# A change to a kernel

A Trainium2 kernel in raw Bass for eight cores. Each change is traced through the code before it is run; then its result is given, and at the end why.

## The inputs

From the reference program:

~~~python
D_MODEL = 2048
BATCH = 4
SEQ = 2048
DEPTH = 1
PLE_DIM = 256
EPS = 1e-6
NEG = -1e30
POOL_WIDTH = D_MODEL // 2
POOL_WINDOWS = (2, 4, 8, 16)
POOL_GROUPS = len(POOL_WINDOWS)
POOL_GROUP_DIM = POOL_WIDTH // POOL_GROUPS
HEAD_DIM = 128
N_HEADS = (D_MODEL // 2) // HEAD_DIM
N_KV_GROUPS = 2
HEADS_PER_GROUP = N_HEADS // N_KV_GROUPS
NSA_WIDTH = N_HEADS * HEAD_DIM
KV_WIDTH = N_KV_GROUPS * HEAD_DIM
N_BRANCH = 3
IN_WIDTH = POOL_WIDTH + NSA_WIDTH + 6 * KV_WIDTH + N_HEADS * N_BRANCH
ATTN_SCALE = HEAD_DIM ** -0.5
CMP_BLOCK = 32
CMP_STRIDE = 16
CMP_HIDDEN = 128
SEL_BLOCK = 64
N_SELECT = 16
SEL_QCHUNK = 32
WINDOW = 512
WIN_QBLOCK = 128
ROPE_THETA = 500000.0
ROPE_DIM = HEAD_DIM // 4
D_FF = -(-8 * D_MODEL // (3 * 256)) * 256
kernel_name = "hymba_pool_nsa_swiglu_ple"
def setup_inputs(seed: int = 0) -> dict:
    key = jax.random.key(seed)
    ks = jax.random.split(key, 24)
    f32 = jnp.float32
    L = DEPTH
    def nrm(k, shape, scale):
        return jax.random.normal(k, shape, f32) * scale
    def gain(k, shape):
        return 1.0 + 0.02 * jax.random.normal(k, shape, f32)
    return {
        'x': jax.random.normal(ks[0], (BATCH, SEQ, D_MODEL), f32),
        'p': jax.random.normal(ks[1], (DEPTH, BATCH, SEQ, PLE_DIM), f32),
        'in_norm_g': gain(ks[2], (L, D_MODEL)),
        'w_in': nrm(ks[3], (L, D_MODEL, IN_WIDTH), D_MODEL ** -0.5),
        'pool_w': nrm(ks[4], (L, POOL_GROUPS, POOL_GROUP_DIM, POOL_GROUP_DIM), POOL_GROUP_DIM ** -0.5),
        'pool_scale': gain(ks[5], (L, POOL_WIDTH)),
        'cmp_k_pe': nrm(ks[6], (L, CMP_BLOCK, HEAD_DIM), 0.02),
        'cmp_k_w1': nrm(ks[7], (L, CMP_BLOCK * HEAD_DIM, CMP_HIDDEN), (CMP_BLOCK * HEAD_DIM) ** -0.5),
        'cmp_k_w2': nrm(ks[8], (L, CMP_HIDDEN, HEAD_DIM), CMP_HIDDEN ** -0.5),
        'cmp_v_pe': nrm(ks[9], (L, CMP_BLOCK, HEAD_DIM), 0.02),
        'cmp_v_w1': nrm(ks[10], (L, CMP_BLOCK * HEAD_DIM, CMP_HIDDEN), (CMP_BLOCK * HEAD_DIM) ** -0.5),
        'cmp_v_w2': nrm(ks[11], (L, CMP_HIDDEN, HEAD_DIM), CMP_HIDDEN ** -0.5),
        'w_out': nrm(ks[12], (L, D_MODEL, D_MODEL), D_MODEL ** -0.5),
        'ffn_norm_g': gain(ks[13], (L, D_MODEL)),
        'w_gate': nrm(ks[14], (L, D_MODEL, D_FF), D_MODEL ** -0.5),
        'w_up': nrm(ks[15], (L, D_MODEL, D_FF), D_MODEL ** -0.5),
        'w_down': nrm(ks[16], (L, D_FF, D_MODEL), D_FF ** -0.5),
        'ple_norm_g': gain(ks[17], (L, D_MODEL)),
        'w_ple_gate': nrm(ks[18], (L, D_MODEL, D_MODEL), D_MODEL ** -0.5),
        'w_ple_proj': nrm(ks[19], (L, PLE_DIM, D_MODEL), PLE_DIM ** -0.5),
        'final_norm_g': gain(ks[20], (D_MODEL,)),
    }
~~~

## The kernel

This version passes the check below. Parts that the changes do not touch are left out, as marked.

~~~python
import numpy as np
from contextlib import ExitStack
import concourse.bass as bass
import concourse.mybir as mybir
from concourse.bass_utils import run_bass_kernel_spmd
F32 = mybir.dt.float32
BF16 = mybir.dt.bfloat16
AF = mybir.ActivationFunctionType
ALU = mybir.AluOpType
BIG = 1.0e30
SCALE = 128.0 ** -0.5
ARENA_BYTES = 212000
X_ORDER = [0, 1, 4, 6, 12, 2, 3, 5, 7, 13, 14, 15, 8, 9, 10, 11]
NQ_FF = [(0, 12), (12, 22), (22, 34), (34, 44)]
class Signal:
    def __init__(self, sem, counts, counted):
        self.sem = sem
        self.counts = counts
        self.counted = counted
        self.n = 0
    def up(self, point):
        self.n += 1
        self.counts[point] = self.n
        return self.sem, 1
    def landed(self, point):
        self.n += 16
        self.counts[point] = self.n
        return self.sem, 16
    def at(self, point):
        return self.sem, self.counts[point] if self.counted else 1
class Arena:
    def __init__(self, nc, nbytes):
        self.nbytes = nbytes
        self.t = nc.alloc_sbuf_tensor("arena", [128, nbytes // 4], F32)
# ... lines 35 to 51 left out
    def __init__(self, arena, start, end, name=""):
        self.a = arena
        self.p = start
        self.end = end
        self.name = name
    def take(self, shape, dtype=F32, parts=128):
        n = int(np.prod(shape)) * (2 if dtype == BF16 else 4)
        n = (n + 31) // 32 * 32
        off = self.p
        self.p += n
        assert self.p <= self.end, ("carver overflow", self.name, self.p, self.end)
        return self.a.view(off, shape, dtype, parts)
def plan_projection():
    plan = []
# ... lines 66 to 69 left out
    def bank(group, b=None):
        if b is None:
            b = turn[0] % 5
            turn[0] += 1
        before = tenant.get(b)
        tenant[b] = group
        return b, before
    def outer(kind, lts, banks, dcs):
        plan.append(("mm", kind, tuple(lts), tuple(banks), tuple(dcs)))
    def ev_a(kind, lt, b):
        sl = None
        if kind != 1:
            sl = stages[0] % 2
            stages[0] += 1
        plan.append(("eva", kind, lt, b, sl, stages[0] - 1))
        return sl, stages[0] - 1
    def ev_b(kind, lt, sl, nth):
        if kind != 1:
            plan.append(("evb", kind, lt, sl, nth))
    def step(new=None):
        done = None
        if begun:
            kind, lt, b = begun.pop(0)
            done = (kind, lt) + ev_a(kind, lt, b)
        if moved:
            ev_b(*moved.pop(0))
        if done is not None:
            moved.append(done)
        if new is not None:
            begun.append(new)
    def proj(kind, lt, extra=()):
        b, before = bank((kind, lt))
        outer(kind, (lt,), ((b, before),), range(16))
        step((kind, lt, b))
        plan.extend(extra)
    t4 = (0, 1, 2, 3)
    b0 = [bank((0, lt), lt) for lt in t4]
# ... lines 107 to 127 left out
    def prep(ch, j):
        if ch < 4 and (ch, j) not in prepared:
            prepared.add((ch, j))
            return [("prep", ch, j)]
        return []
    for ch in (1, 2, 3):
        lts = [4 * ch + i for i in range(4)]
        banks = [bank((0, lt)) for lt in lts]
        for j in range(8):
            plan.extend(prep(ch, j))
            if ch == 1 and j < 2:
                ev_b(*e[2 + j])
# ... lines 140 to 146 left out
        plan.append(("stat1", ch))
        begun.extend((0, lt, bb[0]) for lt, bb in zip(lts, banks))
        step()
        outer(1, lts[0:1], (b,), range(6, 16))
        step((1, lts[0], b[0]))
        plan.extend(prep(ch + 1, 0))
        spread = {2: ([("diag", 0)], [("bcast", 0), ("diag", 1)], [("bcast", 1)]),
                  3: ([("diag", 2)], [("bcast", 2), ("diag", 3)], [("bcast", 3)])}.get(ch, ([], [], []))
        proj(1, lts[1], spread[0])
        plan.extend(prep(ch + 1, 1))
        proj(1, lts[2], prep(ch + 1, 2) + spread[1])
        step()
# ... lines 159 to 168 left out
        b, before = bank((5, i))
# ... lines 170 to 177 left out
FRATE = 80.0 / 150.0
AHEAD = 3
def plan_attention():
    steps = []
    extra = []
    for oi in range(16):
# ... lines 184 to 187 left out
        at = {}
        if oi + 1 < 16:
# ... lines 190 to 192 left out
            for k, f in enumerate(nxt):
                at.setdefault((0, min(6, 3 + ot), min(6, 3 + ot), 8, ntot - 3)[k], []).append(f)
        n = 0
        for br in (1, 2):
# ... lines 197 to 213 left out
    plan = []
# ... lines 215 to 217 left out
    def pour():
# ... lines 219 to 222 left out
        elif f[0] == "u1":
            plan.append(f)
            plan.extend(late)
            late[:] = [("fin", f[1])]
        else:
            plan.extend(late)
            late[:] = []
            plan.append(f + (held6[0],))
            held6[0] = f
    def on7(what):
        plan.append(what + (held7[0],))
        held7[0] = what
# ... lines 235 to 238 left out
    for i in range(len(steps) + AHEAD):
# ... lines 240 to 251 left out
        if credit >= 1.0 and len(fill) > 1:
            pour()
            credit -= 1.0
        if len(fill) <= 1 and not loaded:
            plan.append(("wo",))
            loaded = True
        j = i - AHEAD
        if j >= 0:
# ... lines 260 to 274 left out
def plan_rest(end_of_attention):
    plan = []
    later = []
    count = {"n": 0, "sq": 0, "mid": 0, "norm": 0, "gu": 0, "dn": 0, "ss": 0, "gs": 0, "out": 0}
    def take(key):
        count[key] += 1
        return count[key] - 1
    def square(first):
        if first is None:
            return None
        return (take("sq"), "last" if first == "last" else "first" if first else take("mid"))
    def nsum(pc):
        return lambda: plan.append(("ns", take("norm"), pc))
    def nscale(pc, gi, out=False):
        def f():
            k = count["norm"] - 1
            base = None
            if out:
                base = count["out"]
                count["out"] += 16
            plan.append(("nb", k, pc))
            later.extend(("nx", k, pc, gi, m, base) for m in range(16))
        return f
    def flush():
        plan.extend(later)
        del later[:]
    def blocks(todo, hooks, rate=2):
        for i, f in enumerate(todo):
            f()
            plan.extend(later[:rate])
            del later[:rate]
            for h in hooks.get(i, ()):
                h()
    def o_block(q, mm, t):
        def f():
            m = X_ORDER[q * 4 + mm]
            plan.append(("o", take("n"), q, mm, m, t, square("last" if q == 3 and mm == 3 else q == 0 and mm == 0)))
        return f
    order = [(0, 0), (0, 1), (1, 0), (1, 1), (2, 0), (3, 0), (2, 1), (3, 1)]
    blocks([o_block(q, mm, t) for (q, t) in order for mm in range(4)],
           {0: [lambda: plan.extend([end_of_attention, ("hres",)])], 24: [nsum(0)], 26: [nscale(0, 0)]}, 4)
    flush()
    gu_last = {}
    dn_last = {}
    def g_block(g, half, ci, t):
        def f():
            n = take("n")
            take("n")
            gu_last[g] = n
            plan.append(("g", n, g, half, ci, t, take("ss")))
        return f
    def load_gu(g):
        plan.append(("ldg", g, gu_last.get(g - 2)))
    def load_dn(fq, mq):
        k = take("dn")
        plan.append(("ldd", k, fq, mq, dn_last.get(k - 2)))
        return k
    def d_block(k, fq, mq, mm, t, sq):
        def f():
            n = take("n")
            dn_last[k] = n
            c0, c1 = NQ_FF[fq]
            plan.append(("d", n, k, mm, mq * 4 + mm, t, c1 - c0, square(sq(mq * 4 + mm))))
        return f
    for fq, (c0, c1) in enumerate(NQ_FF):
        grps = list(range(c0 // 2, c1 // 2))
        ks = []
        if fq == 0:
            load_gu(1)
            ks = [load_dn(0, 0), load_dn(0, 1)]
            blocks([g_block(g, half, g * 2 + half, t) for t in range(2) for g in range(2) for half in range(2)],
                   {0: [nsum(1)], 1: [nscale(1, 0)]}, 8)
            grps = grps[2:]
        for g in grps:
            load_gu(g)
            if not ks and g == grps[1]:
                ks = [load_dn(fq, 0), load_dn(fq, 1)]
            blocks([g_block(g, half, g * 2 + half - c0, t) for half in range(2) for t in range(2)], {})
        if fq < 3:
            for mq in range(4):
                if mq >= 2:
                    ks.append(load_dn(fq, mq))
                blocks([d_block(ks[mq], fq, mq, mm, t, lambda m: None) for t in range(2) for mm in range(4)], {})
        else:
            last = lambda m: "last" if m == 15 else m == 0
            plan.append(("ldx", gu_last[20]))
            plan.append(("pg", 0, gu_last[21]))
            blocks([d_block(ks[0], 3, 0, mm, t, last) for t in range(2) for mm in range(4)], {})
            k3 = load_dn(3, 3)
            ks += ["x", k3]
            blocks([d_block(ks[mq], 3, mq, mm, t, last) for t in range(2) for mq in (1, 2, 3) for mm in range(4)],
                   {12: [nsum(0)], 14: [nscale(0, 1)]}, 2)
            flush()
            plan.append(("pg", 1, dn_last["x"]))
    plan.append(("pg", 2, dn_last[k3]))
    plan.append(("pg", 3, dn_last[k3]))
    def f_block(q, mm, pc):
        def f():
            n = take("n")
            take("n")
            m = q * 4 + mm
            plan.append(("f", n, q, mm, m, pc, take("gs"), square("last" if m == 15 else m == 0)))
        return f
    blocks([f_block(q, mm, 0) for q in range(4) for mm in range(4)] + [f_block(q, mm, 1) for q in (0, 1) for mm in range(4)],
           {0: [nsum(1)], 2: [nscale(1, 1)], 16: [nsum(0)]}, 2)
    flush()
    nscale(0, 2, True)()
    plan.extend(("gain0", i) for i in range(16 - NPZ, 16))
    hooks = {i: [lambda i=i: plan.append(("gain", i))] for i in range(NPG)}
    hooks[9] = [nsum(2)]
    hooks[11] = [nscale(2, 2, True)]
    blocks([f_block(q, mm, pc) for pc in (2, 3) for q in (2, 3) for mm in range(4)], hooks, 2)
    plan.append(("root",))
    plan.extend(later[:1])
    del later[:1]
    nsum(3)()
    plan.extend(later[:2])
    del later[:2]
    plan.append(("nbl", count["norm"] - 1, take("n")))
    flush()
    plan.append(("tail",))
    return plan
NPG = 6
NPZ = 6
GRP = [(0, 2), (2, 4), (4, NPG), (NPG, 9), (9, 12), (12, 14), (14, 16)]
PIECES = {0: (0, 0, 512), 1: (1, 0, 512), 2: (1, 0, 256), 3: (1, 256, 512)}
NOT_ = 14
def emit(counts, counted):
    nc = bass.Bass("TRN2", target_bir_lowering=False)
    def din(name, shape):
        return nc.dram_tensor(name, list(shape), F32, kind="ExternalInput").ap()
    xin_d = din("xin", [32, 128, 1024])
    xT_d = din("xT", [16, 128, 1024])
    pT_d = din("pT", [128, 2048])
    gcol_d = din("gcol", [128, 64])
    wU_d = din("wU", [8, 128, 16 * 128])
    wB_d = din("wB", [5, 128, 16 * 512])
    wG_d = din("wG", [128, 16 * 24])
    poolw_d = din("poolw", [128, 4 * 2 * 256])
    pscale_d = din("pscale", [128, 8])
    w1k_d = din("w1k", [128, 32 * 128])
    w1v_d = din("w1v", [128, 32 * 128])
    w2k_d = din("w2k", [128, 128])
    w2v_d = din("w2v", [128, 128])
    pek_d = din("pekT", [128, 32])
    pev_d = din("pevT", [128, 32])
    wout_d = din("wout", [4, 128, 16 * 512])
    wg_d = din("wgate", [22, 128, 16 * 256])
    wu_d = din("wup", [22, 128, 16 * 256])
    wd_d = din("wdown", [16, 128, 12 * 512])
    wpg_d = din("wpg", [4, 128, 16 * 512])
    wpp_d = din("wpp", [4, 128, 2 * 512])
    c_cos_d = din("c_cos", [128, 16 * 32])
    c_sin_d = din("c_sin", [128, 16 * 32])
    c_cvalid_d = din("c_cvalid", [128, 1024])
    c_overlap_d = din("c_overlap", [128, 32])
# ... lines 431 to 435 left out
    out_d = nc.dram_tensor("out", [16, 128, 1024], F32, kind="ExternalOutput").ap()
    st = ExitStack()
    A = Arena(nc, ARENA_BYTES)
    ps = [st.enter_context(nc.psum_tensor(f"ps{i}", [128, 512], F32)) for i in range(8)]
    psb = [p[:].bitcast(BF16) for p in ps]
    def signal(name):
        return Signal(st.enter_context(nc.semaphore(name)), counts.setdefault(name, {}), counted)
    def flat(ap):
        return ap.rearrange("p a b -> p (a b)")
    CONST_END = 26624
    CC = Carver(A, 0, CONST_END, "const")
# ... lines 447 to 459 left out
    GF_OFF = CC.p
# ... lines 461 to 474 left out
    PC = Carver(A, CONST_END, ARENA_BYTES, "persist")
    Q_OFF = PC.p
    qT = PC.take([2, 8, 4, 128], BF16)
    K_OFF = PC.p
    kall = PC.take([8, 2048], BF16)
    v1 = PC.take([4, 16, 132], BF16)
    YMIX_OFF = PC.p
# ... lines 482 to 486 left out
    SLOT = {"A": T0 + 65536, "B": YMIX_OFF + 16384, "C": Q_OFF}
    END0 = T0 + 65536 + 16384
    xs = [A.view(YMIX_OFF + 4096 * i, [2, 512]) for i in range(4)]
    TK = Carver(A, K_OFF, K_OFF + 16384, "prep")
# ... lines 491 to 494 left out
    EC = Carver(A, END0, ARENA_BYTES, "end")
# ... lines 496 to 498 left out
    GFC = Carver(A, GF_OFF, GF_OFF + 8192, "gfc")
    rstdB = GFC.take([8, 144])
    hid = GFC.take([3, 256])
    SMC = Carver(A, CC.p, CONST_END, "small")
# ... lines 503 to 512 left out
    AC = Carver(A, K_OFF + 16384, K_OFF + 32768, "attn")
# ... lines 514 to 518 left out
    PT = [A.view(END0 + 1024 * i, [4, 128], BF16) for i in range(4)]
    HID_OFF = GF_OFF + 4608
# ... lines 521 to 528 left out
    D_END = CONST_END + 65536
# ... lines 530 to 537 left out
    TMP = Carver(A, 768, 12288, "tmp")
# ... lines 539 to 542 left out
    GF = Carver(A, GF_OFF, GF_OFF + 8192, "gf")
# ... lines 544 to 550 left out
    bcS = A.view(T0 + 16384, [256], F32)
    bcZ = A.view(T0 + 16384 + 1024, [512], F32)
    l_gcol, l_tri, l_idf, l_cos, l_sin, l_invc, l_psc, l_vb, l_selb, l_cval, l_E = (
        signal("l_" + n) for n in "gcol tri idf cos sin invc psc vb selb cval E".split())
# ... lines 555 to 573 left out
    pe_s, pe_c1, pe_pv, pe_yt, pe_neg, pe_u, pe_yp = (signal("pe_" + n) for n in "s c1 pv yt neg u yp".split())
    pe_blk, pe_ns, pe_nb = (signal("pe_" + n) for n in "blk ns nb".split())
    a_sq, a_xg, a_ev, a_rt, a_bc, a_cb, a_hid, a_z, a_gate = (signal("a_" + n) for n in "sq xg ev rt bc cb hid z gate".split())
    a_exp, a_yp, a_sq2, a_ns, a_sg, a_gain, a_bcS = (signal("a_" + n) for n in "exp yp sq2 ns sg gain bcS".split())
    a_gz, a_bcZ, p_nz = signal("a_gz"), signal("a_bcZ"), signal("p_nz")
    v_xg, v_acc, v_st, v_rsc, v_dg, v_rt, v_rope, v_ev, v_co = (signal("v_" + n) for n in "xg acc st rsc dg rt rope ev co".split())
    v_rs, v_o1, v_o2, v_c1, v_top, v_sel, v_neg, v_yt, v_u, v_fin = (signal("v_" + n) for n in "rs o1 o2 c1 top sel neg yt u fin".split())
    v_add, v_mul, v_nr, v_nd, v_nx, v_fm, v_og = (signal("v_" + n) for n in "add mul nr nd nx fm og".split())
# ... lines 582 to 585 left out
    def sync(s):
        def load_x(n):
            s.dma_start(out=flat(xs[n % 4]), in_=xin_d[n]).then_inc(*l_xs[n % 4].landed(n))
# ... lines 589 to 591 left out
        for step in P1:
# ... lines 593 to 607 left out
        def load_h(m):
            s.dma_start(out=flat(hres[m]), in_=xT_d[m]).then_inc(*l_h[m].landed("h"))
        score_of = {}
        value_of = {}
        for step in P2:
# ... lines 613 to 632 left out
        for step in P3:
            if step[0] == "hres":
# ... lines 635 to 637 left out
                for m in X_ORDER[12:]:
                    load_h(m)
            elif step[0] == "nx" and step[5] is not None:
                _, k, pc, gi, m, base = step
                t, c0, c1 = PIECES[pc]
                b = (base + m) % NOT_
                if pc == 0 and m >= 16 - NPZ:
                    s.wait_ge(*p_nz.at(m))
                else:
                    s.wait_ge(*v_nx.at((k, m)))
                s.dma_start(out=out_d[m][:, t * 512 + c0:t * 512 + c1], in_=outt[b][:, 0:c1 - c0]).then_inc(*d_out[b].landed(("o", base + m)))
            elif step[0] == "tail":
                for gi, (m0, m1) in enumerate(GRP):
                    if m0 < NPG:
                        continue
                    s.wait_ge(*v_og.at(m1 - 1))
# ... lines 654 to 659 left out
    def gpsimd(p):
        p.memset(ones_f, 1.0).then_inc(*p_one.up(0))
        p.memset(nstt[:, 7, :], 1e-6).then_inc(*p_one.up(1))
        def load_w(slot, key):
            w, src = {"A": wA, "B": wB, "C": wC}[slot], wB_d[key]
            for u in range(4):
                p.dma_start(out=flat(w[:, 4 * u:4 * u + 4, :]), in_=src[:, 2048 * u:2048 * (u + 1)]).then_inc(*l_w[slot, u].landed(key))
# ... lines 667 to 691 left out
        for step in P1:
# ... lines 693 to 708 left out
        def load_u(c):
            p.dma_start(out=flat(Uc[c % 4]), in_=wU_d[c]).then_inc(*l_wU[c % 4].landed(c))
# ... lines 711 to 713 left out
        for step in P2:
# ... lines 715 to 740 left out
        def load_gu(g):
            i = (g % 2) * 2
            p.dma_start(out=flat(wgu[i]), in_=wg_d[g]).then_inc(*l_gu[i].landed(g))
            p.dma_start(out=flat(wgu[i + 1]), in_=wu_d[g]).then_inc(*l_gu[i + 1].landed(g))
# ... lines 745 to 749 left out
        for step in P3:
            if step[0] in ("o", "d", "f"):
                how = step[-1]
                if how is not None and how[1] not in ("first", "last"):
                    pc = step[5]
                    t, c0, c1 = PIECES[pc]
                    k = how[1]
                    a_ = acc[t][:, c0:c1]
                    p.wait_ge(*a_sq2.at(how[0]))
                    if added is not None:
                        p.wait_ge(*p_acc.at(added))
                    added = k
                    p.tensor_tensor(out=a_, in0=a_, in1=sq[k % 2][:, 0:c1 - c0], op=ALU.add).then_inc(*p_acc.up(k))
            elif step[0] == "ldg":
                g, blk = step[1:]
                if g == 1:
                    p.wait_ge(*pe_blk.at(31))
                elif blk is not None:
                    p.wait_ge(*pe_blk.at(blk + 1))
                load_gu(g)
            elif step[0] == "ldd":
                k, fq, mq, blk = step[1:]
                if blk is not None:
                    p.wait_ge(*pe_blk.at(blk))
                p.dma_start(out=flat(wdn[k % 2]), in_=wd_d[fq * 4 + mq]).then_inc(*l_dn[k % 2].landed(k))
# ... lines 775 to 777 left out
            elif step[0] == "pg":
# ... lines 779 to 781 left out
                p.dma_start(out=flat(wpp[q]), in_=wpp_d[q]).then_inc(*l_pp[q].landed("pp"))
            elif step[0] == "nx" and step[2] == 0 and step[5] is not None and step[4] >= 16 - NPZ:
                m = step[4]
                b = (step[5] + m) % NOT_
                p.wait_ge(*a_gz.at(m))
                if step[5] + m >= NOT_:
                    p.wait_ge(*d_out[b].at(("o", step[5] + m - NOT_)))
                p.tensor_tensor(out=outt[b], in0=hres[m][:, 0, :], in1=bcZ, op=ALU.mult).then_inc(*p_nz.up(m))
            elif step[0] == "tail":
                p.wait_ge(*a_bcS.at(0))
                for m in range(NPG):
                    p.tensor_tensor(out=og[:, m], in0=hres[m][:, 1, 256:512], in1=bcS, op=ALU.mult).then_inc(*p_og.up(m))
    def scalar(a):
        def square_x(n):
            k = n % 2
            a.wait_ge(*l_xs[n % 4].at(n))
            if n % 8 == 0:
                if n:
                    a.wait_ge(*v_acc.at(("F", n // 8 - 1)))
                a.activation(out=acc2, in_=xs[n % 4], func=AF.Square).then_inc(*a_sq.up(n))
            else:
                if n > 2:
                    a.wait_ge(*v_acc.at(n - 2 if (n - 2) % 8 else n - 4))
                a.activation(out=sqb[k], in_=xs[n % 4], func=AF.Square).then_inc(*a_sq.up(n))
        for step in P1:
            if step[0] == "prep":
# ... lines 808 to 811 left out
                if n == 0:
                    a.wait_ge(*l_gcol.at(0))
                a.activation(out=xg[:, d, ch * 512:(ch + 1) * 512], in_=xs[n % 4][:, 1, :], func=AF.Copy, scale=gcol[:, 3, d:d + 1]).then_inc(*a_xg.up(n))
            elif step[0] == "stat1":
                ch = step[1]
                a.wait_ge(*v_st.at(ch))
                a.activation(out=stt0[:, ch, 4:8], in_=stt0[:, ch, 0:4], func=AF.Sqrt).then_inc(*a_rt.up(ch))
            elif step[0] == "bcast":
                ch = step[1]
                a.wait_ge(*pe_bc.at(ch))
                a.activation(out=rstdB[:, 2 * ch:2 * ch + 2, :], in_=ps[7][:, 0:288].rearrange("p (a b) -> p a b", a=2), func=AF.Copy).then_inc(*a_bc.up(ch))
            elif step[0] == "eva":
                _, kind, lt, b, sl, nth = step
# ... lines 825 to 827 left out
                if kind == 1:
                    if lt == 0:
                        a.wait_ge(*p_v1.at(0))
                    a.activation(out=v1[:, :, lt, 0:128], in_=p4, func=AF.Copy, scale=rsc[:, lt:lt + 1]).then_inc(*a_ev.up((kind, lt)))
                else:
                    if nth >= 2:
                        a.wait_ge(*pe_tr.at(nth - 2))
                    a.activation(out=stage[sl], in_=p4, func=AF.Copy, scale=rsc[:, lt:lt + 1]).then_inc(*a_ev.up((kind, lt)))
            elif step[0] == "bias":
                kv = step[1]
                a.wait_ge(*pe_cb.at(kv))
                a.activation(out=cbias[:, kv, 0:1], in_=ps[7][:, 508 + kv:509 + kv], func=AF.Copy).then_inc(*a_cb.up(kv))
            elif step[0] == "hid" and step[2] == 1:
                kv = step[1]
# ... lines 842 to 844 left out
                else:
                    a.wait_ge(*p_gelu.at((0, 1)))
                a.activation(out=x_, in_=ps[7][:, 0:254], func=AF.Identity, bias=cbias[:, kv, 0:1]).then_inc(*a_hid.up((kv, 0)))
                a.wait_ge(*a_hid.at((kv, 0)))
                a.activation(out=y_, in_=x_, func=AF.Square, scale=0.044715 ** 0.5).then_inc(*a_hid.up((kv, 1)))
            elif step[0] == "gelu":
                kv = step[1]
                a.wait_ge(*p_y.at((kv, 1)))
                a.activation(out=z_, in_=y_, func=AF.Sigmoid, scale=1.5957691216057308).then_inc(*a_z.up(kv))
            elif step[0] == "gate":
                _, i, b, before = step
                lt = 2 * i + 1
                a.wait_ge(*pe_grp.at((5, i)))
                a.activation(out=gsig[:, i, :], in_=ps[b][:, 0:24], func=AF.Sigmoid, scale=rsc[:, lt:lt + 1]).then_inc(*a_gate.up(i))
            elif step[0] == "c0":
                a.wait_ge(*pe_s.at(("c", 0)))
                a.activation(out=PTc[0].rearrange("p r t -> p (r t)"), in_=ps[7][:], func=AF.Exp, scale=SCALE).then_inc(*a_exp.up(("c", 0)))
        for step in P2:
            if step[0] == "c0":
                _, oi, k = step
                a.wait_ge(*pe_s.at(k))
                if oi >= 2:
                    a.wait_ge(*pe_c1.at((oi - 2, 3)))
                a.activation(out=PTc[oi % 2].rearrange("p r t -> p (r t)"), in_=ps[k % 2][:], func=AF.Exp, scale=SCALE).then_inc(*a_exp.up(k))
            elif step[0] == "A":
                _, i, k, oi, br, kt, si, nst = step
                first = kt == 0 and not (br == 1 and oi % 8 >= 4)
                a.wait_ge(*pe_s.at(k))
                if i >= 4:
                    a.wait_ge(*pe_pv.at(i - 4))
                if first:
                    if i < 2:
                        a.wait_ge(*l_vb.at(0))
                    a.activation(out=PT[i % 4].rearrange("p r t -> p (r t)"), in_=ps[k % 2][:], func=AF.Exp, scale=SCALE, bias=vb[:, 0:1]).then_inc(*a_exp.up(k))
                else:
                    a.activation(out=PT[i % 4].rearrange("p r t -> p (r t)"), in_=ps[k % 2][:], func=AF.Exp, scale=SCALE).then_inc(*a_exp.up(k))
            elif step[0] == "yp":
                m = step[1]
# ... lines 883 to 886 left out
                for dch in range(2):
                    ch = gi * 2 + dch
                    a.activation(out=ymixT[:, ch, q * 256:(q + 1) * 256], in_=ps[6][:, dch * 256:(dch + 1) * 256], func=AF.Copy, scale=pscale[:, ch:ch + 1]).then_inc(*a_yp.up((m, dch)))
        def square(how, n, m, pc):
            if how is None:
                return
            t, c0, c1 = PIECES[pc]
            h = hres[m][:, t, c0:c1]
            a.wait_ge(*v_add.at(n))
            if how[1] == "last":
                dst = sqL[:, 0:c1 - c0]
            elif how[1] == "first":
                dst = acc[t][:, c0:c1]
            else:
                k = how[1]
                dst = sq[k % 2][:, 0:c1 - c0]
                if k >= 2:
                    a.wait_ge(*p_acc.at(k - 2))
            a.activation(out=dst, in_=h, func=AF.Square).then_inc(*a_sq2.up(how[0]))
        for step in P3:
            if step[0] == "o":
                _, n, q, mm, m, t, how = step
                square(how, n, m, t)
            elif step[0] == "d":
                _, n, k, mm, m, t, ncq, how = step
                square(how, n, m, t)
            elif step[0] == "g":
                _, n, g, half, ci, t, ss = step
                a.wait_ge(*pe_blk.at(n))
                if ss >= 2:
                    a.wait_ge(*v_mul.at(ss - 2))
                a.activation(out=sgt[ss % 2], in_=ps[n % 6][:], func=AF.Silu).then_inc(*a_sg.up(n))
            elif step[0] == "f":
                _, n, q, mm, m, pc, gs, how = step
                t, c0, c1 = PIECES[pc]
                w = c1 - c0
                a.wait_ge(*pe_blk.at(n))
                if gs >= 2:
                    a.wait_ge(*v_add.at(n - 4))
                a.activation(out=sgt[gs % 2][:, 0:w], in_=ps[n % 6][:, 0:w], func=AF.Sigmoid).then_inc(*a_sg.up(n))
                square(how, n, m, pc)
            elif step[0] == "ns":
                _, k, pc = step
                nj = (PIECES[pc][2] - PIECES[pc][1]) // 128
                a.wait_ge(*pe_ns.at(k))
                a.activation(out=nstt[:, k, 4:4 + nj], in_=ps[6][:, 0:nj], func=AF.Sqrt, scale=1.0 / 2048, bias=nstt[:, 7, 0:1]).then_inc(*a_ns.up(k))
            elif step[0] == "gain":
                m = step[1]
                a.activation(out=hres[m][:, 1, 256:512], in_=hres[m][:, 1, 256:512], func=AF.Copy, scale=gcol[:, 2, m:m + 1]).then_inc(*a_gain.up(m))
            elif step[0] == "gain0":
                m = step[1]
                if m == 16 - NPZ:
                    a.wait_ge(*pe_nb.at(4))
                    a.activation(out=bcZ, in_=ps[7][:], func=AF.Copy).then_inc(*a_bcZ.up(0))
                a.activation(out=hres[m][:, 0, :], in_=hres[m][:, 0, :], func=AF.Copy, scale=gcol[:, 2, m:m + 1]).then_inc(*a_gz.up(m))
            elif step[0] == "root":
                a.activation(out=nstt[:, 7, 4:5], in_=ones_f[:, 0:1], func=AF.Sqrt)
            elif step[0] == "tail":
                a.wait_ge(*pe_nb.at(6))
                a.activation(out=bcS, in_=ps[nb_last % 6][:, 0:256], func=AF.Copy).then_inc(*a_bcS.up(0))
                for gi, (m0, m1) in enumerate(GRP):
                    if m0 < NPG:
                        a.wait_ge(*p_og.at(m1 - 1))
                        a.dma_start(out=out_d[m0:m1, :, 768:1024].rearrange("m p t -> p m t"), in_=og[:, m0:m1]).then_inc(*d_og[gi].landed(("og", gi)))
    def vector(v):
        for step in P1:
            if step[0] == "prep":
                _, ch, j = step
                n = ch * 8 + j
                d = 2 * j
                if n == 0:
                    v.wait_ge(*l_gcol.at(0))
                v.wait_ge(*l_xs[n % 4].at(n))
                v.tensor_scalar(out=xg[:, d, ch * 512:(ch + 1) * 512], in0=xs[n % 4][:, 0, :], scalar1=gcol[:, 3, d:d + 1], scalar2=None, op0=ALU.mult).then_inc(*v_xg.up(n))
                if j > 0:
                    v.wait_ge(*a_sq.at(n))
                    if j > 1:
                        v.wait_ge(*v_acc.at(n - 1))
                    v.tensor_tensor(out=acc2, in0=acc2, in1=sqb[n % 2], op=ALU.add).then_inc(*v_acc.up(n))
                if j == 7:
                    v.wait_ge(*v_acc.at(n))
                    v.tensor_tensor(out=accF, in0=acc2[:, 0, :], in1=acc2[:, 1, :], op=ALU.add).then_inc(*v_acc.up(("F", ch)))
            elif step[0] == "stat1":
                ch = step[1]
                v.wait_ge(*pe_st.at(ch))
                v.tensor_scalar(out=stt0[:, ch, 0:4], in0=ps[7][:, 0:4], scalar1=1.0 / 2048, scalar2=1e-6, op0=ALU.mult, op1=ALU.add).then_inc(*v_st.up(ch))
                v.wait_ge(*a_rt.at(ch))
                v.reciprocal(out=rsc[:, 4 * ch:4 * ch + 4], in_=stt0[:, ch, 4:8]).then_inc(*v_rsc.up(ch))
            elif step[0] == "diag":
                ch = step[1]
                if ch == 0:
                    v.wait_ge(*l_idf.at(0))
                else:
                    v.wait_ge(*pe_bc.at(ch - 1))
                v.wait_ge(*v_rsc.at(ch))
                for j in range(4):
                    v.tensor_scalar(out=diag0[:, j], in0=ident_f, scalar1=rsc[:, 4 * ch + j:4 * ch + j + 1], scalar2=None, op0=ALU.mult).then_inc(*v_dg.up((ch, j)))
            elif step[0] == "eva" and step[1] != 1:
                _, kind, lt, b, sl, nth = step
# ... lines 986 to 1025 left out
        for step in P2:
# ... lines 1027 to 1091 left out
                    v.scalar_tensor_tensor(out=pl.rearrange("p (a b) -> p a b", a=2), in0=cur[:, :, 16:144], scalar=0.5 / (1 << gi), in1=ubuf[n % 2][:, :, 16:144], op0=ALU.mult, op1=ALU.subtract).then_inc(*v_fin.up(n))
        for step in P3:
            if step[0] == "yt":
                transposed(v, step[1])
            elif step[0] == "o":
                _, n, q, mm, m, t, how = step
                v.wait_ge(*pe_blk.at(n))
                if t == 0:
                    v.wait_ge(*l_h[m].at("h"))
                v.tensor_tensor(out=hres[m][:, t, :], in0=ps[n % 6][:], in1=hres[m][:, t, :], op=ALU.add).then_inc(*v_add.up(n))
            elif step[0] == "g":
                _, n, g, half, ci, t, ss = step
                v.wait_ge(*pe_blk.at(n + 1))
                v.wait_ge(*a_sg.at(n))
                v.tensor_tensor(out=hT[:, ci, t * 512:(t + 1) * 512], in0=ps[(n + 1) % 6][:], in1=sgt[ss % 2], op=ALU.mult).then_inc(*v_mul.up(ss))
            elif step[0] == "d":
                _, n, k, mm, m, t, ncq, how = step
                v.wait_ge(*pe_blk.at(n))
                v.tensor_tensor(out=hres[m][:, t, :], in0=ps[n % 6][:], in1=hres[m][:, t, :], op=ALU.add).then_inc(*v_add.up(n))
            elif step[0] == "f":
                _, n, q, mm, m, pc, gs, how = step
                t, c0, c1 = PIECES[pc]
                g_ = sgt[gs % 2][:, 0:c1 - c0]
                h = hres[m][:, t, c0:c1]
                v.wait_ge(*a_sg.at(n))
                v.tensor_tensor(out=g_, in0=ps[(n + 1) % 6][:, 0:c1 - c0], in1=g_, op=ALU.mult).then_inc(*v_fm.up((gs, 0)))
                v.wait_ge(*v_fm.at((gs, 0)))
                v.tensor_tensor(out=h, in0=g_, in1=h, op=ALU.add).then_inc(*v_add.up(n))
            elif step[0] == "ns":
                _, k, pc = step
                nj = (PIECES[pc][2] - PIECES[pc][1]) // 128
                if k == 0:
                    v.wait_ge(*l_idf.at(0))
                v.wait_ge(*a_ns.at(k))
                v.reciprocal(out=nstt[:, k, 8:8 + nj], in_=nstt[:, k, 4:4 + nj]).then_inc(*v_nr.up(k))
                v.wait_ge(*v_nr.at(k))
                for j in range(nj):
                    v.tensor_scalar(out=diagr[:, j], in0=ident_f, scalar1=nstt[:, k, 8 + j:9 + j], scalar2=None, op0=ALU.mult).then_inc(*v_nd.up((k, j)))
            elif step[0] == "nx":
                _, k, pc, gi, m, base = step
                t, c0, c1 = PIECES[pc]
                if pc == 0 and base is not None and m >= 16 - NPZ:
                    continue
                if m == 0:
                    v.wait_ge(*pe_nb.at(k))
                    v.wait_ge(*v_add.at(add_of[m15_of[k]]))
                if base is None:
                    dst = a2T[t][:, m, :]
                else:
                    b = (base + m) % NOT_
                    if base + m >= NOT_:
                        v.wait_ge(*d_out[b].at(("o", base + m - NOT_)))
                    dst = outt[b][:, 0:c1 - c0]
                v.scalar_tensor_tensor(out=dst, in0=hres[m][:, t, c0:c1], scalar=gcol[:, gi, m:m + 1], in1=ps[7][:, 0:c1 - c0], op0=ALU.mult, op1=ALU.mult).then_inc(*v_nx.up((k, m)))
            elif step[0] == "tail":
                v.wait_ge(*a_bcS.at(0))
                for m in range(NPG, 16):
                    v.scalar_tensor_tensor(out=og[:, m], in0=hres[m][:, 1, 256:512], scalar=gcol[:, 2, m:m + 1], in1=ps[nb_last % 6][:, 0:256], op0=ALU.mult, op1=ALU.mult).then_inc(*v_og.up(m))
    def branch_scale(v, oi, br, dens):
        r_ = rs[scale_no[oi, br] % 2]
        s0 = (oi // 8) * 12 + br
        for i, (h0, h1, ap) in enumerate(dens):
            v.tensor_scalar(out=r_[:, 0, h0:h1], in0=ap, scalar1=1e-30, scalar2=None, op0=ALU.add).then_inc(*v_rs.up((oi, br, i)))
        v.wait_ge(*v_rs.at((oi, br, 1)))
        v.reciprocal(out=r_[:, 1, :], in_=r_[:, 0, :]).then_inc(*v_rs.up((oi, br, 2)))
        v.wait_ge(*v_rs.at((oi, br, 2)))
        if oi < 8 and br == 0:
            v.wait_ge(*a_gate.at(oi))
        v.tensor_tensor(out=r_[:, 2, :], in0=r_[:, 1, :], in1=gsig[:, oi % 8, s0:s0 + 10:3], op=ALU.mult).then_inc(*v_rs.up((oi, br, 3)))
        v.wait_ge(*v_rs.at((oi, br, 3)))
        return r_
    def cmp_at(oi, r):
        if oi == 0:
            return (7, 340) if r == 3 else (6, 161 * r)
        return 4 + r // 2, 161 * (r % 2)
    def importance_and_scale(v, oi):
        v.wait_ge(*pe_c1.at((oi, 3)))
        if oi == 0:
            dens = [(3, 4, ps[7][:, 468:469]), (0, 3, ps[6][:, 128:451:161])]
        else:
            dens = [(2, 4, ps[5][:, 128:290:161]), (0, 2, ps[4][:, 128:290:161])]
        r_ = branch_scale(v, oi, 0, dens)
        if oi % 8 >= 4:
            ib = impb[oi % 2]
            for n, r in enumerate((2, 3, 0, 1)):
                b, c0 = cmp_at(oi, r)
                if n == 0:
                    v.tensor_scalar(out=ib, in0=ps[b][:, c0 + 129:c0 + 161], scalar1=r_[:, 1, r:r + 1], scalar2=None, op0=ALU.mult).then_inc(*v_c1.up(("i", oi, n)))
                else:
                    v.wait_ge(*v_c1.at(("i", oi, n - 1)))
                    v.scalar_tensor_tensor(out=ib, in0=ps[b][:, c0 + 129:c0 + 161], scalar=r_[:, 1, r:r + 1], in1=ib, op0=ALU.mult, op1=ALU.add).then_inc(*v_c1.up(("i", oi, n) if n < 3 else ("imp", oi)))
    def weigh_compressed(v, oi):
        r_ = rs[scale_no[oi, 0] % 2]
        for r in (2, 3, 0, 1):
            b, c0 = cmp_at(oi, r)
            v.tensor_scalar(out=oaccs[oi % 3][:, r, :], in0=ps[b][:, c0:c0 + 128], scalar1=r_[:, 2, r:r + 1], scalar2=None, op0=ALU.mult).then_inc(*v_c1.up((oi, r)))
    def transposed(v, oi):
        g, ot = oi // 8, oi % 8
        v.wait_ge(*pe_yt.at(oi))
        v.tensor_copy(out=ymixT[:, 8 + g * 4:12 + g * 4, ot * 128:(ot + 1) * 128], in_=psb[7][:, 0:512].rearrange("p (r t) -> p r t", r=4)).then_inc(*v_yt.up(oi))
    end_of = {(step[2], step[3]): step[1] for step in P2 if step[0] == "B" and step[5] == step[6] - 1}
    scale_no = {(0, 0): 0}
    for step in P2:
        if step[0] in ("c1", "ev"):
# ... lines 1196 to 1199 left out
    for i, step in enumerate(P3):
        if step[0] in ("o", "d", "f"):
# ... lines 1202 to 1205 left out
    def tensor(t):
        ready = set()
        scored7 = None
        def bank_left(before):
            if before is None:
                return
            if before[0] == 1:
                t.wait_ge(*a_ev.at(before))
            elif before[0] == 5:
                t.wait_ge(*a_gate.at(before[1]))
            else:
                t.wait_ge(*v_rope.at(rope_no[before]))
        for step in P1:
            if step[0] == "mm":
# ... lines 1220 to 1222 left out
                for dc in dcs:
                    if (kind, dc // 4) not in ready:
                        ready.add((kind, dc // 4))
                        t.wait_ge(*l_w[slot, dc // 4].at(kind))
# ... lines 1227 to 1238 left out
            elif step[0] == "stat1":
# ... lines 1240 to 1247 left out
                for j in range(4):
                    mm = t.matmul(ps[7][:, j:j + 1], lhsT=accF[:, j * 128:(j + 1) * 128], rhs=ones_f[:, 0:1], start=True, stop=True)
                mm.then_inc(*pe_st.up(ch))
            elif step[0] == "bcast":
# ... lines 1252 to 1256 left out
                t.matmul(ps[7][:, 0:288].rearrange("p (a b) -> p a b", a=2), lhsT=ones_f, rhs=flat(diag0).rearrange("p (a b) -> p a b", a=2)[:, :, 112:256],
                         start=True, stop=True).then_inc(*pe_bc.up(ch))
            elif step[0] == "evb":
                _, kind, lt, sl, nth = step
# ... lines 1261 to 1295 left out
            elif step[0] == "cout":
# ... lines 1297 to 1302 left out
                else:
                    t.wait_ge(*v_co.at((0, 1)))
                t.matmul(ps[7][:, 0:127], lhsT=w2[0], rhs=geluT[:, g, 0:127], start=True, stop=True).then_inc(*pe_co.up((g, 0)))
                t.wait_ge(*v_co.at((g, 0)))
                t.matmul(ps[7][0:127, 128:256], lhsT=geluT[:, 2 + g, 0:127], rhs=w2[1], start=True, stop=True).then_inc(*pe_co.up((g, 1)))
            elif step[0] == "gate":
                _, i, b, before = step
# ... lines 1310 to 1329 left out
        def bank_free(k):
            if k >= 2:
                t.wait_ge(*a_exp.at(k - 2))
            else:
                bank_left(last_in[k])
        def left6(before):
            if before[0] == "u":
                t.wait_ge(*v_u.at(before[1]))
            elif before[0] == "yp":
                t.wait_ge(*a_yp.at((before[1], 1)))
            else:
                t.wait_ge(*v_c1.at((0, 1)))
                t.wait_ge(*v_ev.at(copied_all))
        def left7(before):
            if before[0] == "yt":
                t.wait_ge(*v_yt.at(before[1]))
            elif before[0] == "c3":
                t.wait_ge(*v_neg.at(before[1]))
            else:
                t.wait_ge(*v_c1.at((0, 3)))
        def transposes(oi):
            t.wait_ge(*v_o2.at((oi, 3)))
            for r in range(4):
                mm = t.transpose(out=psb[7][:, r * 128:(r + 1) * 128], in_=obf[oi % 2][:, r, :], identity=ident)
            mm.then_inc(*pe_yt.up(oi))
        for step in P2:
# ... lines 1356 to 1373 left out
            elif step[0] == "A":
# ... lines 1375 to 1387 left out
                bank_free(k)
                mm = t.matmul(ps[k % 2][:], lhsT=kall[:, row, kt * 128:(kt + 1) * 128], rhs=qT[:, g, ot].rearrange("p r t -> p (r t)"), start=True, stop=(m is None and not chosen))
                if chosen:
                    mm = t.matmul(ps[k % 2][:].rearrange("p (r t) -> p r t", r=4), lhsT=Emat[:, kt, :], rhs=negT[:, g, ot - 4].unsqueeze(1).to_broadcast([128, 4, 128]), start=False, stop=(m is None))
                if m is not None:
                    mm = t.matmul(ps[k % 2][:].rearrange("p (r t) -> p r t", r=4), lhsT=ident, rhs=m.unsqueeze(1).to_broadcast([128, 4, 128]), start=False, stop=True)
                mm.then_inc(*pe_s.up(k))
            elif step[0] == "B":
# ... lines 1396 to 1409 left out
                for r in range(4):
                    mm = t.matmul(ps[2 * br + r // 2][:, 129 * (r % 2):129 * (r % 2) + 129], lhsT=PT[i % 4][:, r, :], rhs=v1[:, vk, kt, 0:129], start=(si == 0 and r % 2 == 0), stop=(si == nst - 1), skip_group_check=True)
                mm.then_inc(*pe_pv.up(i))
            elif step[0] == "yt":
# ... lines 1414 to 1428 left out
            elif step[0] == "yp":
# ... lines 1430 to 1435 left out
                for dch in range(2):
                    for cc in range(2):
                        mm = t.matmul(ps[6][:, dch * 256:(dch + 1) * 256], lhsT=poolw[:, gi, cc, dch * 128:(dch + 1) * 128], rhs=pooled[m % 2][:, cc, :], start=(cc == 0 and dch == 0), stop=(cc == 1), skip_group_check=True)
                mm.then_inc(*pe_yp.up(m))
        left = {}
# ... lines 1441 to 1459 left out
        for step in P3:
# ... lines 1461 to 1463 left out
            elif step[0] == "o":
                _, n, q, mm_, m, tt, how = step
                left[n] = ("add", n)
                block_bank(n)
                if q not in seen:
                    seen.add(q)
                    t.wait_ge(*l_wo[q].at("wo"))
                if ("y", tt) not in seen:
                    seen.add(("y", tt))
                    t.wait_ge(*a_yp.at((15, 1)))
# ... lines 1474 to 1477 left out
            elif step[0] == "g":
# ... lines 1479 to 1482 left out
                for w_, b in ((i, n), (i + 1, n + 1)):
                    block_bank(b)
                    if ("g", g, w_) not in seen:
                        seen.add(("g", g, w_))
                        t.wait_ge(*l_gu[w_].at(g))
                    for dc in range(16):
                        if ("a", tt) not in seen:
                            t.wait_ge(*v_nx.at((tt, dc)))
                        mm = t.matmul(ps[b % 6][:], lhsT=wgu[w_][:, dc, half * 128:(half + 1) * 128], rhs=a2T[tt][:, dc, :], start=(dc == 0), stop=(dc == 15))
                    seen.add(("a", tt))
                    mm.then_inc(*pe_blk.up(b))
            elif step[0] == "d":
# ... lines 1495 to 1497 left out
                if k == "x":
                    w = wdx
                    if ("d", k) not in seen:
                        t.wait_ge(*l_dx.at(0))
                else:
                    w = wdn[k % 2]
                    if ("d", k) not in seen:
                        t.wait_ge(*l_dn[k % 2].at(k))
                seen.add(("d", k))
                if ("h", k, tt) not in seen:
                    seen.add(("h", k, tt))
                    t.wait_ge(*v_mul.at(hidden[k] if tt else hidden[k] - 1))
# ... lines 1510 to 1512 left out
            elif step[0] == "f":
# ... lines 1514 to 1518 left out
                block_bank(n + 1)
                if ("p", q) not in seen:
                    t.wait_ge(*l_pp[q].at("pp"))
                if "pT" not in seen:
                    seen.add("pT")
                    t.wait_ge(*l_pT.at(0))
                for c2 in range(2):
                    mm = t.matmul(ps[(n + 1) % 6][:, 0:w], lhsT=wpp[q][:, c2, mm_ * 128:(mm_ + 1) * 128], rhs=pT[:, c2, tt * 512 + c0:tt * 512 + c1], start=(c2 == 0), stop=(c2 == 1))
                block_bank(n)
                if ("p", q) not in seen:
                    seen.add(("p", q))
                    t.wait_ge(*l_pg[q].at("pg"))
                for dc in range(16):
                    if ("f", tt) not in seen:
                        t.wait_ge(*v_nx.at((2 + tt, dc)))
                    mm = t.matmul(ps[n % 6][:, 0:w], lhsT=wpg[q][:, dc, mm_ * 128:(mm_ + 1) * 128], rhs=a2T[tt][:, dc, c0:c1], start=(dc == 0), stop=(dc == 15))
# ... lines 1535 to 1549 left out
            elif step[0] == "nb":
# ... lines 1551 to 1553 left out
                if k == 5:
                    t.wait_ge(*v_nx.at((4, 15 - NPZ)))
                    t.wait_ge(*a_bcZ.at(0))
                elif k:
                    t.wait_ge(*v_nx.at((k - 1, 15)))
                t.matmul(ps[7][:, 0:w], lhsT=ones_f, rhs=sqL[:, 0:w], start=True, stop=True).then_inc(*pe_nb.up(k))
            elif step[0] == "nbl":
                _, k, n = step
                t.wait_ge(*v_nd.at((k, 1)))
                block_bank(n)
                t.matmul(ps[n % 6][:, 0:256], lhsT=ones_f, rhs=sqL[:, 0:256], start=True, stop=True).then_inc(*pe_nb.up(k))
    def compressed_scores(t, oi, b):
        g, ot = oi // 8, oi % 8
        t.matmul(ps[b][:], lhsT=kcmpT[:, g, :], rhs=qT[:, g, ot].rearrange("p r t -> p (r t)"), start=True, stop=False)
        m = cvalid[:, ot * 128:(ot + 1) * 128]
        return t.matmul(ps[b][:].rearrange("p (r t) -> p r t", r=4), lhsT=ident, rhs=m.unsqueeze(1).to_broadcast([128, 4, 128]), start=False, stop=True)
    def compressed_values(t, oi):
        for r in range(4):
            b, c0 = cmp_at(oi, r)
            t.matmul(ps[b][:, c0:c0 + 161], lhsT=PTc[oi % 2][:, r, :], rhs=vcmp1[:, oi // 8, 0:161], start=(r in ((0, 3) if oi == 0 else (0, 2))), stop=True, skip_group_check=True).then_inc(*pe_c1.up((oi, r)))
    rope_no = {(step[1], step[2]): step[5] for step in P1 if step[0] == "eva"}
    copy_no = {(step[1], step[2]): step[4] for step in P1 if step[0] == "evb"}
# ... lines 1576 to 1578 left out
    for step in P1:
# ... lines 1580 to 1594 left out
    for step in P3:
# ... lines 1596 to 1599 left out
        if step[0] in ("o", "d", "f") and step[-1] is not None:
# ... lines 1601 to 1618 left out
def build():
    counts = {}
    emit(counts, False)
    return emit(counts, True)
def _tile_cols(W, c0, n):
    return np.ascontiguousarray(W[:, c0:c0 + n].reshape(16, 128, n).transpose(1, 0, 2).reshape(128, 16 * n))
def _consts(th):
    f32 = np.float32
    off = 128 * (1 - th)
    L = np.arange(2048)
# ... lines 1629 to 1634 left out
    def tokmaj(a):
        w = a.shape[1]
        return np.ascontiguousarray(a.reshape(16, 128, w).transpose(1, 0, 2).reshape(128, 16 * w))
# ... lines 1638 to 1650 left out
    E = np.zeros((128, 16, 128), f32)
# ... lines 1652 to 1668 left out
def _own_local():
    return np.concatenate([np.arange(256 * i + 128, 256 * i + 256) for i in range(8)])
def _tile_wide(W):
    return np.ascontiguousarray(W.reshape(16, 128, 512).transpose(1, 0, 2).reshape(128, 16 * 512))
# ... lines 1673 to 1720 left out
_NC_CACHE = {}
# ... lines 1722 to 1738 left out
~~~

## The check

Each version is built for the chip and then run in the instruction-level simulator with its race detector on. The run must end, and the outputs must be finite and agree with the reference within bounds. A version can fail by a data race, a semaphore race, a deadlock, NaN or inf, wrong values, a read of memory that it has not written, or a refusal by the build. The simulator fills memory that was never written with NaN and refuses most reads of bytes that still belong to an earlier tile.

## Change 1, to the kernel above

~~~diff
--- before.py
+++ after.py
@@ -379,10 +379,12 @@
            {0: [nsum(1)], 2: [nscale(1, 1)], 16: [nsum(0)]}, 2)
     flush()
     nscale(0, 2, True)()
-    plan.extend(("gain0", i) for i in range(16 - NPZ, 16))
-    hooks = {i: [lambda i=i: plan.append(("gain", i))] for i in range(NPG)}
-    hooks[9] = [nsum(2)]
-    hooks[11] = [nscale(2, 2, True)]
+    plan.append(("bcz", count["norm"] - 1))
+    hooks = {i: [lambda i=i: plan.append(("gain0", 16 - NPZ + i))] for i in range(NPZ)}
+    for i in range(NPG):
+        hooks.setdefault(7 + i, []).append(lambda i=i: plan.append(("gain", i)))
+    hooks[9].append(nsum(2))
+    hooks[11].append(nscale(2, 2, True))
     blocks([f_block(q, mm, pc) for pc in (2, 3) for q in (2, 3) for mm in range(4)], hooks, 2)
     plan.append(("root",))
     plan.extend(later[:1])
@@ -933,11 +935,11 @@
             elif step[0] == "gain":
                 m = step[1]
                 a.activation(out=hres[m][:, 1, 256:512], in_=hres[m][:, 1, 256:512], func=AF.Copy, scale=gcol[:, 2, m:m + 1]).then_inc(*a_gain.up(m))
+            elif step[0] == "bcz":
+                a.wait_ge(*pe_nb.at(step[1]))
+                a.activation(out=bcZ, in_=ps[7][:], func=AF.Copy).then_inc(*a_bcZ.up(0))
             elif step[0] == "gain0":
                 m = step[1]
-                if m == 16 - NPZ:
-                    a.wait_ge(*pe_nb.at(4))
-                    a.activation(out=bcZ, in_=ps[7][:], func=AF.Copy).then_inc(*a_bcZ.up(0))
                 a.activation(out=hres[m][:, 0, :], in_=hres[m][:, 0, :], func=AF.Copy, scale=gcol[:, 2, m:m + 1]).then_inc(*a_gz.up(m))
             elif step[0] == "root":
                 a.activation(out=nstt[:, 7, 4:5], in_=ones_f[:, 0:1], func=AF.Sqrt)
@@ -1134,6 +1136,8 @@
                     continue
                 if m == 0:
                     v.wait_ge(*pe_nb.at(k))
+                    if pc == 0 and base is not None:
+                        v.wait_ge(*a_bcZ.at(0))
                     v.wait_ge(*v_add.at(add_of[m15_of[k]]))
                 if base is None:
                     dst = a2T[t][:, m, :]
~~~

### Trace

1. The diff, hunk by hunk.
 - Plan: six `gain0` steps that followed `nscale(0, 2, True)()` become hooks 0..5 of the last `blocks` call. A new step `("bcz", count["norm"] - 1)` takes their place. The `gain` hooks for m 0..5 move from 0..5 to 7..12. `nsum(2)` and `nscale(2, 2, True)` are now appended to hooks 9 and 11.
 - Scalar: the copy of `ps[7]` to `bcZ`, with its wait on `pe_nb`, leaves `gain0` for a `bcz` branch. Semaphores: `pe_nb`, `a_bcZ`, `a_gz`, `a_gain`.
 - Vector: at m == 0 of a pc 0 output `nx`, a wait on `a_bcZ` is added. Bank 7 is involved.

2. Do the hooks exist when appended to? The first dict has keys 0..5 with NPZ = 6. `setdefault(7 + i, [])` makes keys 7..12. `hooks[9]` holds gain 2 and then receives `nsum(2)`; `hooks[11]` holds gain 4 and then receives `nscale`. The block list has 1 list of pcs (2, 3) times q (2, 3) times 4 = 16 blocks, indices 0..15, so every hook runs. The lambdas bind `i=i`, so m is 10..15 for `gain0` and 0..5 for `gain`. No step is lost or doubled.

3. Is the index in `bcz` right? `take("norm")` runs for nsum(0) and nsum(1) in the first norm, nsum(0) in the last down phase, nsum(1) at hook 0 of the first f call, and nsum(0) at its hook 16: k = 0, 1, 2, 3, 4. `nscale(0, 2, True)` uses k = 4 for `("nb", 4, 0)`. `step[1]` is then 4, equal to the constant in the removed `pe_nb.at(4)`. The tensor branch increments `pe_nb.up(k)` at k = 4, so the key is in `counts` for the second emission.

4. Which waits went with the removed block? `pe_nb.at(4)` stood before the first `gain0` on ScalarE and before every f block of the last call. Now `bcz` stands there, before the same blocks. What depended on that wait:
 - The in-place write of `hres[m][:, 0, :]`, m 10..15, needs the pc 0 squares and adds done. ScalarE itself ran `square`, which waits `v_add.at(n)` before each read.
 - The `nx` of k = 3 reads all of `hres[m][:, 1, :]` on VectorE, and `gain` overwrites columns 256:512. Matmul nb 4 takes `elif k: t.wait_ge(*v_nx.at((k - 1, 15)))`, which is (3, 15). `bcz` waits on nb 4, and the gains come after it in the strict FIFO the Trainium skill gives for ScalarE.
 - Block 7 squares m 15 of pc 2 into `sqL`, which nb 4 reads as its `rhs`. `bcz` orders that as well.
 All three orders stay closed by `a.wait_ge(*pe_nb.at(step[1]))`.

5. Does each Pool product find its scaled input? `blocks` emits f, then two `later` steps, then the hooks. For k = 4, m 0 and 1 follow block 0, m 10 and 11 follow block 5, m 12 and 13 follow block 6, m 14 and 15 follow block 7. `gain0` of m 10 is at hook 0, m 12 at hook 2, m 15 at hook 5. Pool runs `p.wait_ge(*a_gz.at(m))`, with counts 1..6 in the order m 10..15, one incrementing engine. So m = 10 waits for 1 and m = 15 for 6. The positions in the plan do not matter to what Pool reads, since the wait is per m.
 `bcZ` is written by the ACTIVATE in front of all six on the same FIFO engine. The square and sigmoid instructions now between `bcZ` and `a_gz` only put more distance there. The bytes are written before Pool's first read, under that name.

6. Can another write land in `hres[m][:, 0, :]`, or another read, during the spread-out gains? Blocks 0..15 use pc 2 and pc 3, both t = 1, so `h` is in the t = 1 half. VectorE output `nx` for pc 0 covers m 0..9 and `continue`s for m 10..15. Pool reads m only after `a_gz(m)`. The halves are disjoint, and no printed access overlaps.

7. Do the later `gain` steps meet anything at hooks 7..12? They write `hres[m][:, 1, 256:512]` for m 0..5. Blocks 8..15 add into columns 256:512 of m 8..15 only. The k = 5 `nx` reads pc 2, columns 0:256. The Pool tail reads the gained bytes after `p.wait_ge(*a_bcS.at(0))`, and `bcS` is in the ScalarE tail, behind gain 5 at hook 12. Readers for m 6..15 in the tail are on VectorE with their own gain scalar. The delay therefore passes no reader.

8. Bank 7: two readers follow nb 4, the ScalarE copy and the VectorE `nx`. The skill says a bank cannot be accessed by two engines at once, reads included. The new `v.wait_ge(*a_bcZ.at(0))` puts the VectorE reads of m 0..9 behind the copy. The condition `pc == 0 and base is not None` sits inside `m == 0`; for k = 4 that step is not skipped, as 0 < 10. Other norms skip it: k = 2 has base None, k = 5 has pc 2. The next bank writer, nb 5, waits `v_nx.at((4, 15 - NPZ))`, that is (4, 9), and `a_bcZ`. Bank 7 is closed on both sides.

9. Does the new wait form a cycle? VectorE at nx (4, 0) waits `a_bcZ`. ScalarE's `bcz` waits pe_nb 4, whose matmul waits `v_nx` (3, 15), and the printed diagonal writes come from VectorE's `ns` of k = 4; both are ahead of nx (4, 0) in VectorE's queue. `bcz` precedes block 0's sigmoid, so it does not wait on anything in block 0.
 A middle trip, block 5: ScalarE's square waits `p_acc` of two squares back, which Pool issues before its nx 10; Pool's nx 10 needs only hook 0 on ScalarE. At block 7, Pool's nx 14 waits d_out of output 0, whose DMA waits `v_nx` (4, 0). That needs the `bcZ` copy, already past. The last gain, hook 12, waits on nothing. No cycle appears.

10. Do `ns` steps suffer from the new neighbours? At hook 9, gain 2 precedes the k = 5 Sqrt; the gain touches only `hres` m = 2. At hook 11, gain 4 sits before nb 5, which ScalarE does not execute. Block 15's `sqL` write is ordered after nb 5: VectorE's nx (5, 0), poured at block 12, waits pe_nb 5, and block 15's square waits a later `v_add`.

11. Partly left out are the tensor lines before `nb`, `block_bank` and the sync tail; none is changed, and no printed chain has a branch that would catch `bcz` elsewhere. The operands are unchanged: ScalarE reads PSUM and writes fp32 SBUF, and no buffer grows.

12. Weighing: no fault was found. The riskiest new access is the in-place `gain0` write spread among the f blocks, against Pool's reads and the shared `bcZ`; `p.wait_ge(*a_gz.at(m))` closes it, with `pe_nb` 4 in `bcz` guarding what went before. The bank 7 pair is ordered more tightly than earlier. The forecast is that this version passes, with leftover doubt only in the lines left out.

Verdict before the run: it passes the check (chance of passing: 93 in 100).

### Result

The version passed the check. It also gave the right result on a Trainium2 chip.

## Why change 1 passed

A near version failed with a data race:

~~~text
PsumBankConflict: PSUM bank conflict (core 0): Activation READ(ps7) and the earlier DVE READ(ps7) both use PSUM bank 7, partitions 0-31, and nothing orders them: the earlier instruction is DVE instruction #1289 and engine Activation is only synchronized with DVE instructions through #1287.
[cut]
~~~

From that version to this one:

~~~diff
--- before.py
+++ after.py
@@ -380,4 +380,5 @@
     flush()
     nscale(0, 2, True)()
+    plan.append(("bcz", count["norm"] - 1))
     hooks = {i: [lambda i=i: plan.append(("gain0", 16 - NPZ + i))] for i in range(NPZ)}
     for i in range(NPG):
@@ -935,9 +936,9 @@
                 m = step[1]
                 a.activation(out=hres[m][:, 1, 256:512], in_=hres[m][:, 1, 256:512], func=AF.Copy, scale=gcol[:, 2, m:m + 1]).then_inc(*a_gain.up(m))
+            elif step[0] == "bcz":
+                a.wait_ge(*pe_nb.at(step[1]))
+                a.activation(out=bcZ, in_=ps[7][:], func=AF.Copy).then_inc(*a_bcZ.up(0))
             elif step[0] == "gain0":
                 m = step[1]
-                if m == 16 - NPZ:
-                    a.wait_ge(*pe_nb.at(4))
-                    a.activation(out=bcZ, in_=ps[7][:], func=AF.Copy).then_inc(*a_bcZ.up(0))
                 a.activation(out=hres[m][:, 0, :], in_=hres[m][:, 0, :], func=AF.Copy, scale=gcol[:, 2, m:m + 1]).then_inc(*a_gz.up(m))
             elif step[0] == "root":
@@ -1136,4 +1137,6 @@
                 if m == 0:
                     v.wait_ge(*pe_nb.at(k))
+                    if pc == 0 and base is not None:
+                        v.wait_ge(*a_bcZ.at(0))
                     v.wait_ge(*v_add.at(add_of[m15_of[k]]))
                 if base is None:
~~~

The weak spot is bank 7. After broadcast 4, ScalarE copies `ps[7]` into `bcZ` and VectorE reads the same bank in the pc 0 `nx` steps. The deciding rule comes from the message: two reads by different engines in one bank and partitions need an order. The Trainium skill's PSUM page agrees, counting reads against reads.

In the near version the copy sat in `gain0` for m 10, at hook 0. `blocks` emits block 0, then two `nx` steps, then the hook. VectorE's block 0 waited for a sigmoid that ran before the copy, and `nx` (4, 0) then waited only for `pe_nb` and for VectorE's own `v_add`, neither of which follows the copy. ScalarE's last printed VectorE wait before the copy was at most block 0's `v_add`, in `square`. That fits Activation being synchronized through #1287 while #1289 reads the bank; #1289 is likely one of those two `nx` reads.

Here `plan.append(("bcz", count["norm"] - 1))` comes before block 0. ScalarE copies, then runs block 0's sigmoid, and VectorE's block 0 waits with `v.wait_ge(*a_sg.at(n))` before any `nx` of norm 4. The added `v.wait_ge(*a_bcZ.at(0))` states the order directly. The earlier passing kernel had the same indirect protection: its first `gain0` preceded block 0. The bank's next writer waits for (4, 9) and `a_bcZ`.

The trace in hindsight. The forecast was right. Step 8 decided it: it named the two readers of bank 7 and closed them with `v.wait_ge(*a_bcZ.at(0))` and the waits before broadcast 5. It did not notice that the `bcz` position and block 0's `a_sg` wait already give the order. Recounted: norm index 4; m 10 after block 5; m 14 after block 7; output 14 waiting for output 0; norm 5's first `nx` after block 12; all agree with the code. Step 11 rightly left the omitted lines, `block_bank` among them, undecided; the checker's pass and the chip run settle that doubt for this version.

To carry over. When a ScalarE copy out of a PSUM bank is moved in a step plan, check whether VectorE steps that read that bank now come before it, and name the wait that orders the two reads, since reads on two engines conflict too.
